# A change to a kernel

A Trainium2 kernel in raw Bass. Each change is traced through the code before it is run; then its result is given, and at the end why.

## The inputs

From the reference program:

~~~python
D_MODEL = 1024
BATCH = 1
SEQ = 1024
DEPTH = 1
MEM_LEN = 256
EXPAND = 2
D_MIX = EXPAND * D_MODEL
GLA_HEADS = 4
GLA_HEAD_K = 128
GLA_HEAD_V = 256
GLA_KEY_WIDTH = GLA_HEADS * GLA_HEAD_K
GLA_VAL_WIDTH = GLA_HEADS * GLA_HEAD_V
GLA_LOWRANK = 16
GLA_GATE_TAU = 16.0
HGRN_HEADS = 4
HGRN_HEAD_DIM = 128
HGRN_WIDTH = HGRN_HEADS * HGRN_HEAD_DIM
LB_FLOOR = 1e-30
XATTN_HEADS = 4
XATTN_HEAD_DIM = 128
XATTN_WIDTH = XATTN_HEADS * XATTN_HEAD_DIM
SPLIT_SIZES = (GLA_KEY_WIDTH, GLA_KEY_WIDTH, GLA_VAL_WIDTH, GLA_LOWRANK,
               HGRN_WIDTH, HGRN_WIDTH, HGRN_WIDTH,
               XATTN_WIDTH,
               D_MIX)
D_IN_PROJ = 6160
CHUNK = 16
NORM_EPS = 1e-6
GRID_W = 64
CTX_LEN = 256
N_MIXERS = 2
N_CONV_LAYERS = (DEPTH + N_MIXERS - 1) // N_MIXERS
N_DELTA_LAYERS = DEPTH // N_MIXERS
CONV_WIDTH = 31
DN_HEADS = 8
DN_HEAD_DIM = D_MODEL // DN_HEADS
DN_SHORT_CONV = 5
DN_CHUNK = 64
N_DIRS = 2
DN_QKV = 3 * D_MODEL
FFN_HIDDEN = 4 * D_MODEL
EPS = 1e-6
def setup_inputs(seed=0):
    out = dict(first_inputs(seed))
    for name, value in second_inputs(seed + 1).items():
        if name != "x":
            out[name + "_2"] = value
    return out
def setup_inputs(seed=0):
    import zlib
    import numpy as np
    out = dict(_drawn_inputs(seed))
    spreads = {}
    factors = {'gla_b_gate': 3.319,
     'norm1_g_2': 8.0,
     'norm2_g_2': 17.492,
     'final_g_2': 19.491,
     'conv_b_pw1_2': 8.0,
     'conv_b_dw_2': 8.0,
     'conv_ln_g_2': 23.051,
     'conv_ln_b_2': 23.63,
     'conv_b_pw2_2': 40.894}
    for name, (base, spread) in spreads.items():
        noise = np.random.default_rng([zlib.crc32(name.encode()), seed]).standard_normal(out[name].shape)
        drawn = base * np.exp(spread * noise) if base else spread * noise
        out[name] = __import__('jax').numpy.asarray(drawn.astype(out[name].dtype))
    for name, factor in factors.items():
        out[name] = (out[name] * factor).astype(out[name].dtype)
    return out
~~~

## The kernel

This version passes the check below. Parts that the changes do not touch are left out, as marked.

~~~python
from collections import Counter
from contextlib import ExitStack
import numpy as np
import concourse.bass as bass
from concourse import mybir
F32 = mybir.dt.float32
F32R = mybir.dt.float32r
U8 = mybir.dt.uint8
ALU = mybir.AluOpType
ACT = mybir.ActivationFunctionType
AXX = mybir.AxisListType.X
T = 1024
# ... lines 13 to 19 left out
NSEG = T // SEG
TAPS = 31
PAD = TAPS // 2
SEGP = SEG + 2 * PAD
NG = 4
GT = 4
HG = 8
NH = 2 * GT
NW = 4
# ... lines 29 to 35 stand in the diff
                "w2_out": 0.75},
        "pool": {"ptap": 1.45, "split": 2.5}}
AHEAD = 2.5
# ... lines 39 to 42 left out
VECS = [("norm_w", 8), ("b_gate", 4), ("gla_nw", 2), ("lb", 4), ("hgrn_nw", 1), ("mem_nw", 8), ("x_nw", 1),
        ("fin_w", 8), ("c", 8), ("b_mod", 48), ("n1", 8), ("n2", 8), ("fin_g", 8), ("b_pw1", 16),
        ("w_dw", 8 * TAPS), ("b_dw", 8), ("ln_g", 8), ("ln_b", 8), ("b_pw2", 8)]
# ... lines 46 to 50 left out
def unit_plan():
    plan = [("glr",)]
    for h in range(4):
        plan += [("gq", h), ("gk", h), ("gv", h, 0), ("gv", h, 1)]
        if h == 0:
            plan += [("mk", i) for i in range(4)] + [("mv", i) for i in range(4)]
    for p in range(2):
        for h in (2 * p, 2 * p + 1):
            plan += [("hq", h), ("hf", h)]
# ... lines 60 to 68 stand in the diff
    mlp = [[], []]
    for h in range(2):
        mlp[h] += [("w1", i, h) for i in range(GT)]
        for g in range(AHEAD_GROUPS):
            if g + 1 < AHEAD_GROUPS:
                mlp[h] += [("w1", (g + 1) * GT + i, h) for i in range(GT)]
            elif h:
                mlp[h] += [("w1", (g + 1) * GT + i, 2) for i in range(GT)]
            mlp[h] += [("w2", g, j, h) for j in range(4)]
    plan += [("pw2", f, 0) for f in range(8)] + mlp[0][:-4]
    plan += [("pw2", f, 1) for f in range(8)] + mlp[0][-4:] + mlp[1]
    for g in range(AHEAD_GROUPS, HG):
        if g + 1 < HG:
            plan += [("w1", (g + 1) * GT + i, 2) for i in range(GT)]
        plan += [("w2", g, j, 2) for j in range(4)]
    return plan
# ... lines 85 to 91 stand in the diff
        self.items, self.n = items, 0
class Plan:
    def __init__(self):
        self.order, self.nth, self.kinds = [], {}, Counter()
        self.use, self.uses, self.ended = {}, Counter(), {}
        self.square, self.before_conv, self.after_conv = {}, {}, set()
        self.now = {"pe": 0.0, "dve": 0.0, "pool": 0.0}
    def piece(self, kind, *a):
        for eng in ("dve", "pool"):
            if kind in COST[eng]:
                self.now[eng] = max(self.now[eng], 0 if kind in ("tap", "ptap") else self.now["pe"]) + COST[eng][kind]
        self.kinds[kind] += 1
        self.nth[(kind,) + a] = self.kinds[kind]
        self.order.append((kind,) + a)
    def take(self, ring, *name):
        bank = ring.items[ring.n % len(ring.items)]
        ring.n += 1
        self.uses[bank] += 1
        self.use[name] = (bank, self.uses[bank])
def make_plan():
    P = Plan()
    piece, take = P.piece, P.take
    G, S, O = Ring([0, 1, 2]), Ring([3, 4]), Ring([6, 7])
    n_units = len(UNITS)
    loaded, split, ended = [4], [0], P.ended
    at_unit = [0]
    now = P.now
    lanes = {"dve": [], "pool": []}
    hi_by, ahead = ["act"], [AHEAD]
    def u_split():
# ... lines 122 to 128 stand in the diff
        loaded[0] += 1
    def u_advance(j):
        while loaded[0] < min(n_units, j + NW) and loaded[0] - NW in ended:
            u_load()
# ... lines 133 to 138 stand in the diff
        u_advance(j)
        return j
    def u_done(j, *name):
        ended[j] = name
        u_advance(at_unit[0] - 1)
    bg, bg2 = [], []
    credit, rate, turn = [0.0], [0.5], [0]
    def tick(us):
        credit[0] += rate[0] * us
        while credit[0] >= 1.0 and (bg or bg2):
            credit[0] -= 1.0
            step()
        if not (bg or bg2):
            credit[0] = min(credit[0], 1.0)
        now["pe"] += us
        for lane in lanes:
            while lanes[lane] and now[lane] < now["pe"] + ahead[0]:
                lane_step(lane)
    def lane_add(lane, work):
        if not lanes[lane]:
            now[lane] = max(now[lane], now["pe"])
        lanes[lane].append(work)
    def lane_step(lane):
        try:
            next(lanes[lane][0])
        except StopIteration:
            lanes[lane].pop(0)
    def lanes_step():
        lane_step(min((x for x in lanes if lanes[x]), key=lambda x: now[x]))
# ... lines 168 to 175 left out
    def drain(upto=0):
        while len(bg) > upto:
            step()
        while bg2 and not upto:
            step_in(bg2)
# ... lines 181 to 189 left out
    def project(kind, out, n, before=None):
# ... lines 191 to 207 left out
    hi_by[0] = "pool"
# ... lines 209 to 212 left out
        for _ in range(4):
# ... lines 214 to 265 left out
        for _ in range(LATER[0]):
            yield
        piece("scale", n, hh)
        for _ in range(LATER[1]):
# ... lines 270 to 359 left out
    for h in range(4):
        if h:
            project(("gq", h), "q_out", h, lambda: drain(1))
# ... lines 363 to 377 left out
    for p in range(2):
        for i in range(2):
            n = 4 + 2 * p + i
            project(("hq", n - 4), "q_out", n, lambda: drain(1 if i == 0 else 0))
# ... lines 382 to 387 left out
    for h in range(4):
        project(("xq", h), "q_out", 8 + h, lambda: drain(1))
# ... lines 390 to 393 left out
    def oi_load(e):
# ... lines 395 to 477 left out
    drain()
# ... lines 479 to 485 left out
    B = Ring([0, 1, 2, 3, 4, 5])
# ... lines 487 to 498 left out
        for _ in range(WAIT[0] + h):
# ... lines 500 to 504 left out
        for _ in range(WAIT[1]):
# ... lines 506 to 524 left out
    drain()
    P.before_conv = {b: max((n for n in P.use if P.use[n][0] == b), key=lambda n: P.use[n][1]) for b in (4, 5)}
    B = Ring([0, 1, 2, 3])
# ... lines 528 to 550 left out
    def together(kinds, names):
        js = [u_get(*kind) for kind in kinds]
        for name in names:
            take(B, *name)
# ... lines 555 to 557 left out
    def own_norm(h):
        piece("r1_dg", h)
        for _ in range(8):
            yield
        take(S, "r1_row", h)
        piece("r1_row", h)
        for _ in range(3):
            yield
        for f in range(8):
            piece("pre", f, h)
            yield
    def means(h):
        take(S, "mean", h)
        left = list(range(8))
        while left:
            ready = [f for f in left if (f, h) in co_done and (now["pe"] > co_done[f, h] + LATE or len(co_done) == 8 + 8 * h)]
            if ready:
                f = min(ready, key=lambda f: co_done[f, h])
                left.remove(f)
                piece("mean", f, h, len(left))
                now["pe"] += 4 * PASS
            yield
    def normed(h):
        take(S, "ysum", h)
# ... lines 582 to 603 stand in the diff
            if f:
                piece("z_lo", h, f - 1)
            yield
        piece("z_lo", h, 7)
    def conv_norm(h):
        yield from means(h)
        yield from normed(h)
    hi_by[0] = "act"
    bg.append(between_blocks(1))
# ... lines 613 to 615 left out
    for h in range(2):
        for f in range(8):
            while not up_free[(8 * h + f) % 10]:
                lanes_step()
            up_free[(8 * h + f) % 10] = False
            if f == 0 and h == 0:
                names = [("pa", 0, 0), ("pg", 0, 0)]
                together(names, names)
            else:
# ... lines 625 to 641 stand in the diff
            for _ in range(taps.get(n, 0)):
                if lanes["dve"]:
                    lane_step("dve")
# ... lines 645 to 652 stand in the diff
        def done(f):
            piece("pw2", f, h)
# ... lines 655 to 660 left out
        for f in range(2, 8):
            if f == 7:
                ahead[0] = 0.0
            product("pw2", f, h)
            done(f)
        ahead[0] = AHEAD
    def before_mlp(h):
# ... lines 668 to 670 left out
        for _ in range(WAIT[2]):
# ... lines 672 to 709 left out
    while not all((f, 1) in co_done for f in range(8)):
        lanes_step()
    drain()
    B = Ring([0, 1, 2, 3, 4, 5])
# ... lines 714 to 716 left out
    drain()
# ... lines 718 to 722 left out
    def last_norm(h):
        for _ in range(WAIT[0] + h):
# ... lines 725 to 728 left out
        for _ in range(WAIT[2]):
# ... lines 730 to 732 left out
        for k in range(8):
            piece("final", h, k)
    for g in range(AHEAD_GROUPS, HG):
# ... lines 736 to 740 left out
        else:
            sq["last"] = {}
            out_pair("w2", "w2_out", g, 0, (4,))
            out_halves("w2", "w2_out", g, (4,), lambda: bg.append(last_norm(0)))
            drain()
            bg.append(last_norm(1))
            drain()
# ... lines 748 to 750 left out
class Signals(dict):
# ... lines 752 to 756 left out
class Waits:
    def __init__(self, eng):
        self.eng, self.seen = eng, {}
    def wait_ge(self, sem, count):
# ... lines 761 to 767 stand in the diff
        base = [16512]
        END = 229344
        def at(name, cols, dt, off):
            assert off + cols * size[dt] <= END, (name, off + cols * size[dt] - END)
            return nc.alloc_sbuf_tensor_at(name, [128, cols], dt, offset=off)
        def take(name, cols, dt=F32):
            o = base[0]
            base[0] += (cols * size[dt] + 31) // 32 * 32
            return at(name, cols, dt, o)
        P = make_plan()
        nth, use, ended = P.nth, P.use, P.ended
        sig = Signals(nc, es)
        BANKS = [es.enter_context(nc.psum_tensor(f"B{i}", [128, 512], F32))[:, :] for i in range(8)]
        full = [sig[f"full{i}"] for i in range(8)]
        taken = [sig[f"taken{i}"] for i in range(8)]
        K4 = 4096
        hb0 = base[0]
        HB = take("HB", 2 * 8 * T, F32R)
        WH = take("WH", NW * 1024, F32R)
        wl0 = base[0]
        WL = take("WL", NW * 1024, F32R)
        RAW = at("RAW", NW * 1024, F32, wl0)
# ... lines 790 to 797 left out
        x0 = base[0]
# ... lines 799 to 846 left out
        MV = at("MV", 1024, F32, o + 5 * K4)
        PP = at("PP", 768, F32, o + 6 * K4)
        PT = at("PT", 512, F32, o + 6 * K4 + 3072)
        sets = [[at(f"set{i}{n}", 1024, F32, res0 + (3 * i + a) * K4) for a, n in enumerate("qkg")] for i in range(2)]
        TB = at("TB", 1024, F32, res0 + 6 * K4)
        AB = at("AB", 1024, F32, res0 + 7 * K4)
# ... lines 853 to 856 left out
        def decay(n, l, hh):
            if l == 0:
                return half(sets[n % 2][2], hh)
            o = 512 * hh + sum(256 >> i for i in range(l - 1))
            return TB[:, o:o + (256 >> (l - 1))]
        xo = x0 + K4
        GA = [at(f"GA{i}", 1024, F32, xo + i * K4) for i in range(2)]
        OI = [at(f"OI{i}", 1024, F32, xo + (2 + i) * K4) for i in range(2)]
        MX = [(at(f"MXH{i}", 1024, F32R, xo + (4 + 2 * i) * K4), at(f"MXL{i}", 1024, F32R, xo + (5 + 2 * i) * K4))
              for i in range(NM_)]
        MACC = [at(f"MACC{i}", 512, F32, xo + 14 * K4 + i * 2048) for i in range(2)]
        MRAW = at("MODRAW", 1536, F32, xo + 14 * K4 + 4096)
        ACC = {1: at("ACC1", 1024, F32, xo + 2 * K4), 2: at("ACC2", 1024, F32, xo + 3 * K4)}
        SQ = {1: [at(f"SQP{i}", 512, F32, xo + i * 2048) for i in range(4)]}
        SQ[2] = SQ[1]
        DG = at("DG", 1024, F32, xo + 14 * K4)
        TM = [at(f"TM{i}", 512, F32, xo + 6 * K4 + i * 2048) for i in range(4)]
        UPW = NSEG // 2 * SEGP
# ... lines 875 to 891 stand in the diff
            return ACC[3][:, :] if which == 3 else cut(ACC[which], h)
        def seg(b):
# ... lines 894 to 896 left out
        def tap(f, h, k):
            return seg(up_of(f, h)[:, :])[:, :, k:k + SEG]
        def wcol(f, k):
            return vcol("w_dw", f * TAPS + k)
        FIN = [at(f"FIN{i}", 1024, F32, hb0 + i * K4) for i in range(8)]
        SQ[4] = [at(f"SQ4{i}", 512, F32, hb0 + i * 2048) for i in range(4)]
# ... lines 903 to 908 stand in the diff
        for p in P.order:
            if p[0] == "turn_o":
# ... lines 911 to 914 left out
        fin_n = {p[1:]: i for i, p in enumerate(p for p in P.order if p[0] == "rms")}
        def wait_full(w, *name):
            b, i = use[name]
            w.wait_ge(full[b], i)
        def wait_taken(w, *name):
            b, i = use[name]
# ... lines 921 to 927 stand in the diff
        def wait_x_done(w):
            w.wait_ge(sig["x_lo"], 8)
            w.wait_ge(sig["x_add0"], 3)
            w.wait_ge(sig["x_add1"], 3)
        def pe_program(pe):
            w = Waits(pe)
            def start(name, first=True):
# ... lines 935 to 937 left out
                if name in P.after_conv:
# ... lines 939 to 948 stand in the diff
                        w.wait_ge(sig["x_lo"], k + 1)
                    else:
                        w.wait_ge(sig[f"x_hi{k % 2}"], k // 2 + 1)
                else:
                    kind = {1: ("m1_hi", "m1_lo"), 2: ("z_hi", "z_lo"), 3: ("m2_hi", "m2_lo")}[gen][part]
                    w.wait_ge(sig[kind], nth[kind, h, k])
            def proj(j, k, nk, names):
# ... lines 956 to 958 left out
                for n, (a, part) in enumerate(((hi, 0), (hi, 1), (lo, 0))):
# ... lines 960 to 1086 left out
            def turn_o(n, hh, f):
# ... lines 1088 to 1129 left out
            def wo(j, k, nk, names, g, f):
# ... lines 1131 to 1177 left out
            def r1_row(h):
# ... lines 1179 to 1185 left out
            def ysum(f, h):
# ... lines 1187 to 1191 left out
                i.then_inc(done if f == 7 else sig["ysum"], 1)
            def ln_row(h):
                row(("ln_row", h), LNDG[h][:, :], "ln_r")
            work = dict(proj=proj, x_sum=x_sum, x_row=x_row, m_sum=m_sum, m_row=m_row, mk=mk, mv=mv, values=values,
# ... lines 1196 to 1200 left out
            for kind, *a in P.order:
                if kind in work:
                    work[kind](*a)
# ... lines 1204 to 1211 left out
        def wait_product(w, h):
            wait_full(w, "pg", 7, h)
        def wait_conv_over(w):
            w.wait_ge(sig["taps_end"], P.kinds["taps_end"])
            w.wait_ge(sig["ptap"], P.kinds["ptap"])
        def wait_mixers_done(w):
            wait_full(w, "turn_o", 11, 1, 0)
# ... lines 1219 to 1223 left out
        def set_free(w, n):
            if n < 2:
                wait_x_done(w)
            elif n < 10:
                wait_full(w, "o", n - 2, 7)
            else:
                wait_full(w, "x_score", n - 2, 7)
# ... lines 1231 to 1242 stand in the diff
        def wait_own_norm(w, f, h):
            w.wait_ge(sig["pre"], nth["pre", f, h])
        osq_n = {p[1:]: i + 1 for i, p in enumerate(p for p in P.order if p[0] in ("chunk", "x_value"))}
        added = {}
        for p in P.order:
            if p[0] == "sq_add":
                added.setdefault((p[1], p[3]), []).append(p[1:])
        pool_taps = [p[1:] for p in P.order if p[0] == "ptap"]
        def square_ready(w, which, f, h):
            if which < 3:
                wait_taken(w, "wo_out", 3, f, h)
                w.wait_ge(sig["mix_m"], nth["mix", 15, 1])
# ... lines 1255 to 1265 stand in the diff
                wait_taken(w, "w2_out", HG - 1, f, h)
        def act_program(ac):
# ... lines 1268 to 1270 left out
            def x_hi_lo(k):
                if k % 2 == 0:
                    w.wait_ge(sig[f"d_x{k}"], 16)
# ... lines 1274 to 1280 stand in the diff
            def x_square(k):
                w.wait_ge(sig[f"d_x{k}"], 16)
# ... lines 1283 to 1365 left out
            def chunk(n, c):
# ... lines 1367 to 1370 left out
                if n:
                    wait_full(w, "turn_o", n - 1, c // 4, 1 if n <= 4 else 0)
                copy(OSB[:, c * dv:(c + 1) * dv], BANKS[b][:, 0:dv]).then_inc(taken[b], 1)
                squares_of(n, c, dv)
            def turn_o(n, hh, f):
                b, i = use["turn_o", n, hh, f]
                m = ot_n[n, hh, f]
                wait_full(w, "turn_o", n, hh, f)
# ... lines 1379 to 1391 left out
            def x_value(n, t):
# ... lines 1393 to 1395 left out
                wait_full(w, "turn_o", n - 1, t // 4, 0)
# ... lines 1397 to 1414 left out
            def sq(which, f, h):
# ... lines 1416 to 1420 left out
                ac.activation(SQ[which][i][:, :], rh(f, h), ACT.Square, **kw).then_inc(sig["sq"], 1)
# ... lines 1422 to 1430 left out
            def m2_hi(h, k):
# ... lines 1432 to 1437 left out
                ac.activation(hb(0, k, h), TN[h][k % 2][:, :], ACT.Identity,
                              bias=modcol[:, 24 + k:25 + k]).then_inc(sig["m2_hi"], 1)
            def glu(f, h):
                b, i = use["pg", f, h]
                n = 8 * h + f
                wait_full(w, "pg", f, h)
# ... lines 1444 to 1448 left out
            def pre(f, h):
                if f == 7:
                    wait_taken(w, "r1_row", h)
                else:
                    w.wait_ge(sig["pre_x"], nth["pre", f, h] - h)
                w.wait_ge(sig["gbv"], 1)
# ... lines 1455 to 1461 stand in the diff
                    wait_out_product(w)
                ac.activation(seg(CO[h][f][:, :]), tap(f, h, 0), ACT.Identity, scale=wcol(f, 0),
                              bias=vcol("b_dw", f)).then_inc(sig["ptap0"], 1)
            def ptap(f, h, k):
                n = pool_taps.index((f, h, k))
                if n >= 2:
                    w.wait_ge(sig["ptap"], n - 1)
                ac.activation(seg(PR[n % 2][:, :]), tap(f, h, k), ACT.Copy, scale=wcol(f, k)).then_inc(sig["ptap_act"], 1)
            def ysq(f, h):
                if f == 7:
                    wait_taken(w, "mean", h)
# ... lines 1473 to 1479 stand in the diff
                    w.wait_ge(sig["ysum"], nth["ysum", f - 4, h] - h)
                ac.activation(YT[h][f % 4][:, :], CO[h][f][:, :], ACT.Square).then_inc(sig["ysq"], 1)
            def z_hi(h, f):
                c = CO[h][f][:, :]
                if f == 7:
                    wait_taken(w, "ln_row", h)
                else:
# ... lines 1487 to 1496 stand in the diff
                n = nth["hid", i, h]
# ... lines 1498 to 1503 left out
                if h:
# ... lines 1505 to 1511 stand in the diff
            work = dict(x_hi_lo=x_hi_lo, split=split, x_square=x_square, x_row=x_row, m_square=m_square, m_row=m_row,
                        mk_out=mk_out, mv_out=mv_out, gate_up=gate_up, gate_log=gate_log, gate_exp=gate_exp, v_out=v_out,
                        bounds=bounds, forget=forget, turn_k=turn_k, chunk=chunk, turn_o=turn_o, x_score=x_score,
                        x_turn=x_turn, x_value=x_value, silu_c=silu_c, mix=mix, sq_first=sq_first, sq=sq, m1_hi=m1_hi,
                        m2_hi=m2_hi, glu=glu, pre=pre, ptap0=ptap0, ptap=ptap, ysq=ysq, z_hi=z_hi, hid=hid)
            w.wait_ge(sig["d_vec"], 16)
            w.wait_ge(sig["d_ident"], 16)
            for kind, *a in P.order:
                if kind in work:
                    work[kind](*a)
        def dve_program(dv):
# ... lines 1523 to 1734 left out
            def sq_add(which, f, h):
# ... lines 1736 to 1741 left out
                tt(acc, acc, SQ[which][i][:, :], ALU.add).then_inc(sig["sq_add"], 1)
# ... lines 1743 to 1778 left out
            def m1_lo(h, k):
                w.wait_ge(sig["m1_hi"], nth["m1_hi", h, k])
                stt(hb(1, k, h), TM[(8 * h + k) % 4][:, :], modcol[:, k:k + 1], hb(0, k, h).bitcast(F32), ALU.add,
# ... lines 1782 to 1791 stand in the diff
                times_row(TN[h][k % 2][:, :], k, h, A2[:, k:k + 1], "n3_row", 8 * h + k, "m2_mul")
            def m2_lo(h, k):
                w.wait_ge(sig["m2_hi"], nth["m2_hi", h, k])
                stt(hb(1, k, h), TN[h][k % 2][:, :], modcol[:, 24 + k:25 + k], hb(0, k, h).bitcast(F32), ALU.add,
                    ALU.subtract).then_inc(sig["m2_lo"], 1)
            def glu(f, h):
                b, i = use["pa", f, h]
                n = 8 * h + f
                wait_full(w, "pa", f, h)
                wait_taken(w, "pg", f, h)
# ... lines 1802 to 1807 left out
            def tap_(f, h, k):
                n = nth["tap", f, h, k]
                acc, src = sums[k % 2], tap(f, h, k)
                if k == 0:
                    up_ready(w, f, h)
                if k < 2:
                    if n <= 2:
                        wait_taken(w, *P.before_conv[4 + k])
                    elif k == 0:
                        w.wait_ge(sig["tap"], n - 1)
                    else:
                        w.wait_ge(sig["taps_end"], nth["taps_end", f, h] - 1)
                    if k == 0:
                        i = ts(acc, src, wcol(f, 0), vcol("b_dw", f), ALU.mult, ALU.add)
                    else:
                        i = ts(acc, src, wcol(f, 1), None, ALU.mult)
                else:
                    w.wait_ge(sig["tap"], n - 2)
# ... lines 1826 to 1834 stand in the diff
                i.then_inc(sig["tap"], 1)
            def taps_end(f, h):
                co = CO[h][f][:, :]
                w.wait_ge(sig["tap"], nth["tap", f, h, TAPS - 1])
                tt(co, co, BANKS[5], ALU.add).then_inc(sig["taps_end"], 1)
            def r1_dg(h):
                w.wait_ge(sig["n1_pow"], 2 * h + 1)
                wait_out_product(w)
                if h:
                    wait_full(w, "r1_row", 0)
                tt(*spread_of(DGR[:, :], hs(R1, h), 4), ALU.mult).then_inc(sig["r1_dg"], 1)
            def pre(f, h):
                b, i = use["r1_row", h]
                wait_full(w, "r1_row", h)
# ... lines 1849 to 1860 left out
            def ln_r(h):
                b, i = use["ysum", h]
# ... lines 1863 to 1869 stand in the diff
                tt(*spread_of(LNDG[h][:, :], hs(RV, h), 4), ALU.mult).then_inc(sig["ln_r"], 1)
            def z_mul(h, f):
                b, i = use["ln_row", h]
                c = CO[h][f][:, :]
                wait_full(w, "ln_row", h)
                w.wait_ge(sig["ysq"], nth["ysq", f, h])
# ... lines 1876 to 1883 stand in the diff
                tt(GBV, modcol[:, 16:24], vcols("b_pw2", 8), ALU.mult).then_inc(sig["gbv"], 1)
            def a2():
# ... lines 1886 to 1894 left out
                stt(rh(f, h), BANKS[b], modcol[:, 16 + f:17 + f], rh(f, h), ALU.mult, ALU.add).then_inc(taken[b], 1)
            def n3_sum(h):
# ... lines 1897 to 1906 stand in the diff
                n = nth["hid", i, h]
                w.wait_ge(sig["hid_relu"], n)
# ... lines 1909 to 1928 left out
            def final(h, k):
# ... lines 1930 to 1932 left out
                stt(rh(k, h), rh(k, h), vcol("fin_g", k), BANKS[b], ALU.mult,
                    ALU.mult).then_inc(taken[b] if k == 7 else sig["final"], 1)
            work = dict(x_hi_lo=x_hi_lo, x_square=x_square, mask=mask, x_sum=x_sum, x_diag=x_diag, m_square=m_square,
# ... lines 1936 to 1939 left out
                        m1_lo=m1_lo, m2_mul=m2_mul, m2_lo=m2_lo, glu=glu, tap=tap_, taps_end=taps_end,
                        r1_dg=r1_dg, pre=pre, ysub=ysub, ln_r=ln_r, z_mul=z_mul, z_lo=z_lo, gbv=gbv, a2=a2, pw2=pw2, n3_sum=n3_sum, n3_row=n3_row, hid=hid,
                        w2_out=w2_out, n4_sum=n4_sum, n4_row=n4_row, final=final)
            w.wait_ge(sig["d_vec"], 16)
            w.wait_ge(sig["d_ident"], 16)
            for kind, *a in P.order:
                if kind in work:
                    work[kind](*a)
        def pool_program(po):
# ... lines 1949 to 1957 left out
            def x_square(k):
                if k % 2 and k > 1:
                    w.wait_ge(sig["x_sq"], k + 1)
                    if k > 3:
                        w.wait_ge(sig["x_add1"], k // 2 - 1)
# ... lines 1963 to 1974 stand in the diff
                root(xr_r, "x_pow")
# ... lines 1976 to 1998 left out
            def ptap(f, h, k):
                n = pool_taps.index((f, h, k))
# ... lines 2001 to 2007 left out
            def ln_r(h):
                wait_taken(w, "ysum", h)
# ... lines 2010 to 2016 left out
            work = dict(x_hi_lo=x_hi_lo, x_square=x_square, split=split, x_sum=x_sum, m_sum=m_sum, rms=rms, mix=mix,
# ... lines 2018 to 2021 left out
            for kind, *a in P.order:
                if kind in work:
                    work[kind](*a)
        def sp_program(sp):
            w = Waits(sp)
            def load_x(k):
                sp.dma_start(xr[k], xT[:, k, :]).then_inc(sig[f"d_x{k}"], 16)
# ... lines 2029 to 2035 stand in the diff
                wait_taken(w, "turn_o", n, hh, f)
                sp.dma_start(oscr[e, :, hh * 512:(hh + 1) * 512], OT[m % 4][:, :]).then_inc(sig[f"d_ot{m % 4}"], 16)
            def oi_load(e):
# ... lines 2039 to 2043 left out
                sp.dma_start(OI[e % 2][:, :], oscr[e, :, :]).then_inc(sig[f"d_oi{e % 2}"], 16)
            def mod_load(i):
# ... lines 2046 to 2049 left out
                sp.dma_start(MRAW[:, i % 3 * 512:i % 3 * 512 + 512], wmod[i, :, :]).then_inc(sig[f"d_mod{i % 3}"], 16)
            def res_load(f):
                wait_mixers_done(w)
                load_x(f)
            def final(h, k):
                if k == 7:
                    wait_taken(w, "n4_row", h)
# ... lines 2057 to 2063 stand in the diff
            load(0)
            load_x(1)
            load_x(2)
            load(1)
            for k in range(3, 8):
                load_x(k)
            sp.dma_start(mraw[:, :], memT).then_inc(sig["d_mem"], 16)
            load(2)
            sp.dma_start(mst[:, :], masks_d).then_inc(sig["d_mask"], 16)
            sp.dma_start(gupt[0:16, :], gup).then_inc(sig["d_gup"], 16)
            load(3)
            for kind, *a in P.order:
                if kind in work:
                    work[kind](*a)
# ... lines 2078 to 2080 left out
        def _(eng):
            pe_program(eng)
        @block.scalar
        def _(eng):
            act_program(eng)
        @block.vector
        def _(eng):
            dve_program(eng)
        @block.gpsimd
        def _(eng):
            pool_program(eng)
        @block.sync
        def _(eng):
            sp_program(eng)
def lay_out(inputs):
# ... lines 2096 to 2100 left out
    at = 0
# ... lines 2102 to 2107 left out
    wall = np.zeros((len(WALL), 128, 1024), np.float32)
# ... lines 2109 to 2117 left out
        elif n in ("gv", "hi"):
            t = cols(w_in, OFF[n] + u[1] * 256, 256, 4 * u[2], 4)
        elif n in OFF:
# ... lines 2121 to 2133 left out
        wall[i].reshape(t.shape)[...] = t
    wm = f["w_mod_2"][0]
    wmod = np.ascontiguousarray(wm.reshape(8, 128, 12, 512).transpose(2, 0, 1, 3)).reshape(96, 128, 512)
    def col(a):
        return a.reshape(-1, 128).T
    dw = f["conv_w_dw_2"][0].T.reshape(8, 128, TAPS).transpose(1, 0, 2).reshape(128, 8 * TAPS)
    parts = {"norm_w": f["norm_w"], "b_gate": f["gla_b_gate"], "gla_nw": f["gla_norm_w"], "lb": f["hgrn_lower_bounds"],
# ... lines 2141 to 2144 left out
    vecs = np.concatenate([dw if n == "w_dw" else col(parts[n]) for n, _ in VECS], axis=1)
    xT = f["x"][0].T.reshape(8, 128, T).transpose(1, 0, 2)
    memT = f["mem"][0].T.reshape(8, 128, 256).transpose(1, 0, 2).reshape(128, 2048)
# ... lines 2148 to 2154 left out
    arrays = {"wall": wall, "wmod": wmod, "xT": xT, "memT": memT, "vecs": vecs, "gup": f["gla_w_gate_up"][0],
              "ident": ident, "masks": masks}
    return {n: np.ascontiguousarray(a) for n, a in arrays.items()}
def kernel(**inputs):
    import concourse.bacc as bacc
    from concourse.bass_utils import run_bass_kernel_spmd
    nc = bacc.Bacc("TRN2", target_bir_lowering=False, num_devices=1)
    arrays = lay_out(inputs)
# ... lines 2163 to 2168 stand in the diff
~~~

## The check

Each version is built for the chip and then run in the instruction-level simulator with its race detector on. The run must end, and the outputs must be finite and agree with the reference within bounds. A version can fail by a data race, a semaphore race, a deadlock, NaN or inf, wrong values, a read of memory that it has not written, or a refusal by the build. The simulator fills memory that was never written with NaN and refuses most reads of bytes that still belong to an earlier tile.

## Change 1, to the kernel above

~~~diff
--- before.py
+++ after.py
@@ -29,7 +29,7 @@
 NM_ = 5
 RATE = [0.9, 1.1, 2.5, 2.2, 0.85]
 WAIT = [4, 11, 3]
-BY_POOL = (1, 5)
+BY_POOL = ((1, 3, 5), (1, 5))
 AHEAD_GROUPS = 4
 COST = {"dve": {"glu": 0.75, "tap": 0.69, "taps_end": 0.7, "ysub": 0.7, "ln_r": 0.8, "z_mul": 0.7, "z_lo": 0.7, "pre": 0.75,
                 "pw2": 0.75, "sq_add": 0.7, "m1_mul": 0.75, "m1_lo": 0.75, "m2_mul": 0.75, "m2_lo": 0.75, "hid": 1.4,
@@ -60,9 +60,13 @@
         plan += [("hi", p, 0), ("hi", p, 1)]
     plan += [("xq", h) for h in range(4)]
     plan += [("gate", e) for e in range(5)]
+    ahead = [("ahead", kind, f) for f in range(8) for kind in ("pa", "pg")]
     for g in range(NG):
-        plan += [("wo", g, j) for j in range(4)]
-        plan += [("gate", e) for e in range(4 * g + 5, min(4 * g + 9, 16))]
+        for u in [("wo", g, j) for j in range(4)] + [("gate", e) for e in range(4 * g + 5, min(4 * g + 9, 16))]:
+            plan.append(u)
+            if g < NG - 1 and ahead:
+                plan.append(ahead.pop(0))
+    assert not ahead
     for h in range(2):
         for f in range(8):
             plan += [("pa", f, h), ("pg", f, h)]
@@ -85,7 +89,12 @@
 UNITS = unit_plan()
 BY_TOKENS = ("pa", "pg", "pw2", "w1", "w2")
 def contents(unit):
-    return unit[:-1] if unit[0] in BY_TOKENS else unit
+    return unit[1:] if unit[0] == "ahead" else unit[:-1] if unit[0] in BY_TOKENS else unit
+def is_ahead(unit):
+    return unit[0] == "ahead"
+def is_split(unit):
+    return unit[0] in ("pa", "pg")
+AHEAD_UNITS = [u[1:] for u in UNITS if is_ahead(u)]
 WALL = list(dict.fromkeys(contents(u) for u in UNITS))
 class Ring:
     def __init__(self, items):
@@ -122,7 +131,8 @@
         q = split[0]
         while loaded[0] <= q:
             u_load()
-        piece("split", q, hi_by[0])
+        if not is_split(UNITS[q]):
+            piece("split", q, hi_by[0])
         split[0] += 1
     def u_load():
         piece("load", loaded[0])
@@ -133,6 +143,12 @@
         while split[0] < min(n_units, j + 3, loaded[0]):
             u_split()
     def u_get(*kind):
+        while is_ahead(UNITS[at_unit[0]]):
+            j = at_unit[0]
+            at_unit[0] += 1
+            u_advance(j)
+            piece("put_back", j)
+            ended[j] = ("put_back",)
         j = at_unit[0]
         assert UNITS[j] == kind, (UNITS[j], kind)
         at_unit[0] += 1
@@ -582,22 +598,17 @@
         for f in range(8):
             piece("ysub", f, h)
             piece("ysq", f, h)
-            if f:
-                piece("ysum", f - 1, h)
-            yield
-        if h == 0:
-            take(B, "r1_row", 0)
-            piece("r1_row", 0)
-            for f in range(8):
-                piece("pre", f, 0)
-        piece("ysum", 7, h)
-        yield
+            if f >= 3:
+                piece("ysum", f - 3, h)
+            yield
+        for f in range(5, 8):
+            piece("ysum", f, h)
+            yield
         piece("ln_r", h)
-        yield
-        yield
+        for _ in range(5):
+            yield
         take(S, "ln_row", h)
         piece("ln_row", h)
-        yield
         for f in range(8):
             piece("z_mul", h, f)
             piece("z_hi", h, f)
@@ -625,17 +636,18 @@
                 product("pa", f, h)
                 product("pg", f, h)
             piece("glu", f, h)
-            if f in BY_POOL:
+            if f in BY_POOL[h]:
                 lane_add("pool", conv_pool(f, h))
             else:
                 lane_add("dve", conv_dve(f, h))
             if f == 1 and not h:
                 drain()
                 piece("pads", 1)
-                piece("r1_dg", 0)
+            if f == 4 and not h:
+                drain()
+                bg.append(own_norm(0))
         if not h:
-            drain()
-            bg.append(means(0))
+            bg.append(conv_norm(0))
     def beside(work, taps):
         for n, _ in enumerate(work):
             now["pe"] = max(now["pe"], now["dve"])
@@ -645,8 +657,8 @@
     while not all((f, 0) in co_done for f in range(8)):
         lanes_step()
     while bg:
+        now["pe"] = max(now["pe"], now["dve"])
         step_in(bg)
-    beside(normed(0), {9: 2, 10: 1})
     sq["n"] = 0
     sq["last"] = {}
     def second_product(h):
@@ -761,7 +773,7 @@
         if self.seen.get(id(sem), 0) < count:
             self.eng.wait_ge(sem, count)
             self.seen[id(sem)] = count
-def build_program(nc, wall, wmod, xT, memT, vecs, gup, ident_d, masks_d, out, oscr):
+def build_program(nc, wall, wmod, xT, memT, vecs, gup, ident_d, masks_d, out, oscr, parts):
     es = ExitStack()
     with es:
         size = {F32: 4, F32R: 4, U8: 1}
@@ -875,17 +887,18 @@
         K2 = 2048
         SG = [at(f"SG{i}", 512, F32, x0 + i * K2) for i in range(2)]
         CO = [[at(f"CO{f}", 512, F32, x0 + (2 + f) * K2) for f in range(8)],
-              [at(f"COB{f}", 512, F32, hb0 + (8 + f) * K4 + K2) for f in range(8)]]
-        YT = [[at(f"YT{h}{i}", 512, F32, x0 + (10, 18)[h] * K2 + i * K2) for i in range(4)] for h in range(2)]
-        LNDG = [at(f"LNDG{h}", 512, F32, x0 + (14, 22)[h] * K2) for h in range(2)]
+              [at(f"COB{f}", 512, F32, x0 + 18 * K2 + (8 + f) % 10 * UPW * 4 if f not in BY_POOL[1] else
+                  x0 + 21 * K2 + 10 * UPW * 4 if f == BY_POOL[1][0] else hb0 + (8 + f) * K4 + K2) for f in range(8)]]
+        YT = [[at(f"YT{h}{i}", 512, F32, (x0 + (10 + i) * K2, hb0 + (4 + i) * K4 + K2)[h]) for i in range(4)] for h in range(2)]
+        LNDG = [at(f"LNDG{h}", 512, F32, (x0 + 14 * K2, hb0 + 3 * K4 + K2)[h]) for h in range(2)]
         RL = at("RL", 512, F32, x0 + 16 * K2)
         ACC[3] = at("ACC3", 512, F32, x0 + 17 * K2)
         UP = [at(f"UP{i}", UPW, F32, x0 + 18 * K2 + i * UPW * 4) for i in range(10)]
         PR = [at(f"PR{i}", 512, F32, x0 + 18 * K2 + 10 * UPW * 4 + i * K2) for i in range(2)]
         DGR = at("DGR", 512, F32, x0 + 20 * K2 + 10 * UPW * 4)
-        SQ[3] = [at(f"SQ3{h}{i}", 512, F32, (hb0 + (2 + i) * K4 + K2, x0 + (23 + i) * K2)[h]) for h in range(2) for i in range(2)]
-        TN = [[at(f"TN{h}{i}", 512, F32, (hb0 + i * K4 + K2, x0 + (25 + i) * K2)[h]) for i in range(2)] for h in range(2)]
-        DG3 = [at(f"DG3{h}", 512, F32, (hb0 + 4 * K4 + K2, x0 + 27 * K2)[h]) for h in range(2)]
+        SQ[3] = [at(f"SQ3{h}{i}", 512, F32, x0 + ((12, 23)[h] + i) * K2) for h in range(2) for i in range(2)]
+        TN = [[at(f"TN{h}{i}", 512, F32, x0 + ((10, 25)[h] + i) * K2) for i in range(2)] for h in range(2)]
+        DG3 = [at(f"DG3{h}", 512, F32, x0 + (14, 27)[h] * K2) for h in range(2)]
         HID = [[[at(f"HID{'HL'[part]}{i}{h}", 512, F32R, x0 + (h * 18 + 2 * i + part) * K2) for h in range(2)]
                 for part in range(2)] for i in range(NH)]
         def acc_of(which, h):
@@ -903,6 +916,13 @@
         ACC[4], DG4 = FIN[2], FIN[3]
         def slot(q):
             return slice(q % NW * 1024, q % NW * 1024 + 1024)
+        raw_n, parts_n, at_slot = {}, {}, Counter()
+        for q, u in enumerate(UNITS):
+            kind = "parts" if is_split(u) else "raw"
+            at_slot[kind, q % NW] += 1
+            (parts_n if is_split(u) else raw_n)[q] = at_slot[kind, q % NW]
+        back_n = {q: 1 + sum(is_ahead(UNITS[p]) for p in range(q % NW, q, NW)) for q, u in enumerate(UNITS) if is_ahead(u)}
+        back_of = {u[1:]: q for q, u in enumerate(UNITS) if is_ahead(u)}
         def generation(j):
             return {"pa": 1, "pg": 1, "pw2": 2, "w1": 3}.get(UNITS[j][0], 0)
         ot_n = {}
@@ -921,7 +941,9 @@
             w.wait_ge(taken[b], i)
         def wait_unit_read(w, q):
             name = ended[q]
-            if name[0] == "mv_end" and name[1] < 3:
+            if is_ahead(UNITS[q]):
+                w.wait_ge(sig[f"d_back{q % NW}"], 32 * back_n[q])
+            elif name[0] == "mv_end" and name[1] < 3:
                 w.wait_ge(sig["mv_unit"], name[1] + 1)
             else:
                 wait_full(w, *(("mv_out", 1) if name[0] == "mv_end" else name))
@@ -939,10 +961,16 @@
                     w.wait_ge(sig["taps_end"], P.kinds["taps_end"])
                 return BANKS[b], full[b]
             def weights(j):
-                w.wait_ge(sig[f"w_hi{j % NW}"], j // NW + 1)
+                if is_split(UNITS[j]):
+                    w.wait_ge(sig[f"d_hi{j % NW}"], 16 * parts_n[j])
+                else:
+                    w.wait_ge(sig[f"w_hi{j % NW}"], raw_n[j])
                 return WH[:, slot(j)], WL[:, slot(j)]
             def wait_low(j):
-                w.wait_ge(sig[f"w_lo{j % NW}"], j // NW + 1)
+                if is_split(UNITS[j]):
+                    w.wait_ge(sig[f"d_lo{j % NW}"], 16 * parts_n[j])
+                else:
+                    w.wait_ge(sig[f"w_lo{j % NW}"], raw_n[j])
             def wait_hb(gen, part, k, h):
                 if gen == 0:
                     if part:
@@ -1231,12 +1259,12 @@
         def up_ready(w, f, h):
             wait_taken(w, "pa", f, h)
         def last_tap(w, f, h):
-            if f in BY_POOL:
+            if f in BY_POOL[h]:
                 w.wait_ge(sig["ptap_act"], nth["ptap", f, h, TAPS - 1])
             else:
                 w.wait_ge(sig["tap"], nth["tap", f, h, TAPS - 1])
         def conv_done(w, f, h):
-            if f in BY_POOL:
+            if f in BY_POOL[h]:
                 w.wait_ge(sig["ptap"], nth["ptap", f, h, TAPS - 1])
             else:
                 w.wait_ge(sig["taps_end"], nth["taps_end", f, h])
@@ -1255,11 +1283,9 @@
                 w.wait_ge(sig["mix_lo"], nth["mix", 15, 1])
             elif which == 3:
                 w.wait_ge(sig["m1_lo"], 16)
+                w.wait_ge(sig["z_lo"], 8 * h + 8)
                 if h:
-                    wait_conv_over(w)
                     wait_full(w, "n3_sum", 0)
-                else:
-                    wait_product(w, 1)
                 wait_taken(w, "pw2", f, h)
             else:
                 wait_full(w, "hid", 4 * HG - 1, 1)
@@ -1274,7 +1300,7 @@
                     copy(hb(0, k), xr[k], scale=vcol("norm_w", k)).then_inc(sig["x_hi0"], 1)
             def split(q, by):
                 if by == "act":
-                    w.wait_ge(sig[f"d_raw{q % NW}"], 16 * (q // NW + 1))
+                    w.wait_ge(sig[f"d_raw{q % NW}"], 16 * raw_n[q])
                     if q >= NW:
                         wait_unit_read(w, q - NW)
                     copy(WH[:, slot(q)], RAW[:, slot(q)]).then_inc(sig[f"w_hi{q % NW}"], 1)
@@ -1455,7 +1481,7 @@
                 ac.activation(rh(f, h), rh(f, h), ACT.Identity, bias=GBV[:, f:f + 1]).then_inc(sig["pre"], 1)
             def ptap0(f, h):
                 up_ready(w, f, h)
-                if h:
+                if h and f != BY_POOL[1][0]:
                     wait_product(w, 1)
                 else:
                     wait_sums(w)
@@ -1473,7 +1499,7 @@
                 else:
                     w.wait_ge(sig["ysub"], nth["ysub", f, h] - h)
                 if h:
-                    wait_conv_over(w)
+                    wait_product(w, 1)
                 else:
                     wait_out_product(w)
                 if f >= 4:
@@ -1487,10 +1513,9 @@
                     w.wait_ge(sig["z_mul"], nth["z_mul", h, f] - h)
                 ac.activation(c, c, ACT.Silu, scale=vcol("ln_g", f), bias=vcol("ln_b", f)).then_inc(sig["z_silu"], 1)
                 w.wait_ge(sig["z_silu"], nth["z_hi", h, f])
+                wait_product(w, h)
                 if h:
-                    w.wait_ge(sig["m2_lo"], 8)
-                else:
-                    wait_product(w, 0)
+                    wait_full(w, "ln_row", 1)
                 copy(hb(0, f, h), c).then_inc(sig["z_hi"], 1)
             def hid(i, h):
                 b, u = use["hid", i, h]
@@ -1505,7 +1530,7 @@
                     w.wait_ge(sig["m2_lo"], 16)
                 else:
                     up_ready(w, 7, 1)
-                    w.wait_ge(sig["z_lo"], 8)
+                    w.wait_ge(sig["m2_lo"], 8)
                 if i >= NH:
                     wait_full(w, "w2_out", i // GT - 2, 7, h)
                 copy(HID[i % NH][0][h][:, :], BANKS[b]).then_inc(sig["hid_hi"], 1)
@@ -1782,10 +1807,7 @@
                     ALU.subtract).then_inc(sig["m1_lo"], 1)
             def m2_mul(h, k):
                 w.wait_ge(sig["a2"], 2)
-                if h:
-                    wait_conv_over(w)
-                else:
-                    wait_product(w, 1)
+                w.wait_ge(sig["z_lo"], 8 * h + 8)
                 if k >= 2:
                     w.wait_ge(sig["m2_lo"], 8 * h + k - 1)
                 wait_taken(w, "pw2", k, h)
@@ -1826,9 +1848,7 @@
                     out_ = acc
                     if k == TAPS - 1:
                         out_ = seg(CO[h][f][:, :])
-                        if h:
-                            wait_product(w, 1)
-                        else:
+                        if h == 0:
                             wait_sums(w)
                             wait_out_product(w)
                     i = stt(out_, src, wcol(f, k), acc, ALU.mult, ALU.add)
@@ -1863,7 +1883,7 @@
                 wait_full(w, "ysum", h)
                 ts(hs(RV, h), BANKS[b][:, 0:4], 1.0 / D, EPS, ALU.mult, ALU.add).then_inc(taken[b], 1)
                 if h:
-                    wait_conv_over(w)
+                    wait_product(w, 1)
                 else:
                     wait_out_product(w)
                 w.wait_ge(sig["ln_pow"], h + 1)
@@ -1876,8 +1896,7 @@
                 tt(c, c, BANKS[b], ALU.mult).then_inc(taken[b] if f == 7 else sig["z_mul"], 1)
             def z_lo(h, f):
                 w.wait_ge(sig["z_hi"], nth["z_hi", h, f])
-                if h == 0:
-                    wait_product(w, 0)
+                wait_product(w, h)
                 tt(hb(1, f, h), CO[h][f][:, :], hb(0, f, h).bitcast(F32), ALU.subtract).then_inc(sig["z_lo"], 1)
             def gbv():
                 wait_mod(w, 4, 5)
@@ -1897,10 +1916,7 @@
                 mean_plus_eps(hs(R3, h), ("n3_sum", h), slice(4 * h, 4 * h + 4), D)
             def n3_row(h):
                 w.wait_ge(sig["n3_pow"], h + 1)
-                if h:
-                    wait_conv_over(w)
-                else:
-                    wait_product(w, 1)
+                w.wait_ge(sig["z_lo"], 8 * h + 8)
                 tt(*spread_of(DG3[h][:, :], hs(R3, h), 4), ALU.mult).then_inc(sig["n3_row"], 1)
             def hid(i, h):
                 b, u = use["hid", i, h]
@@ -1963,12 +1979,12 @@
                     po.tensor_tensor(acc01[1][:, :], acc01[1][:, :], xsq[2 + k // 2 % 2][:, :], ALU.add).then_inc(sig["x_add1"], 1)
             def split(q, by):
                 raw, hi, lo = RAW[:, slot(q)], WH[:, slot(q)], WL[:, slot(q)]
-                w.wait_ge(sig[f"d_raw{q % NW}"], 16 * (q // NW + 1))
+                w.wait_ge(sig[f"d_raw{q % NW}"], 16 * raw_n[q])
                 if q >= NW:
                     wait_unit_read(w, q - NW)
                 if by == "pool":
                     po.tensor_scalar(hi, raw, 1.0, 0.0, ALU.mult, ALU.add).then_inc(sig[f"w_hi{q % NW}"], 1)
-                w.wait_ge(sig[f"w_hi{q % NW}"], q // NW + 1)
+                w.wait_ge(sig[f"w_hi{q % NW}"], raw_n[q])
                 po.tensor_tensor(lo, raw, hi.bitcast(F32), ALU.subtract).then_inc(sig[f"w_lo{q % NW}"], 1)
             def x_sum():
                 wait_taken(w, "x_sum")
@@ -2029,7 +2045,21 @@
             def load(q):
                 if q >= NW:
                     wait_unit_read(w, q - NW)
-                sp.dma_start(RAW[:, slot(q)], wall[WALL.index(contents(UNITS[q])), :, :]).then_inc(sig[f"d_raw{q % NW}"], 16)
+                if is_split(UNITS[q]):
+                    of = contents(UNITS[q])
+                    back = back_of[of]
+                    w.wait_ge(sig[f"d_back{back % NW}"], 32 * back_n[back])
+                    n = AHEAD_UNITS.index(of)
+                    sp.dma_start(WH[:, slot(q)], parts[n, 0, :, :]).then_inc(sig[f"d_hi{q % NW}"], 16)
+                    sp.dma_start(WL[:, slot(q)], parts[n, 1, :, :]).then_inc(sig[f"d_lo{q % NW}"], 16)
+                else:
+                    sp.dma_start(RAW[:, slot(q)], wall[WALL.index(contents(UNITS[q])), :, :]).then_inc(sig[f"d_raw{q % NW}"], 16)
+            def put_back(q):
+                n = AHEAD_UNITS.index(contents(UNITS[q]))
+                w.wait_ge(sig[f"w_hi{q % NW}"], raw_n[q])
+                sp.dma_start(parts[n, 0, :, :], WH[:, slot(q)]).then_inc(sig[f"d_back{q % NW}"], 16)
+                w.wait_ge(sig[f"w_lo{q % NW}"], raw_n[q])
+                sp.dma_start(parts[n, 1, :, :], WL[:, slot(q)]).then_inc(sig[f"d_back{q % NW}"], 16)
             def turn_o(n, hh, f):
                 m = ot_n[n, hh, f]
                 e = 2 * n + f if n < 4 else 4 + n
@@ -2057,7 +2087,7 @@
                 else:
                     w.wait_ge(sig["final"], 7 * h + k + 1)
                 sp.dma_start(out[k * 128:(k + 1) * 128, h * 512:(h + 1) * 512], rh(k, h)).then_inc(sig["d_out"], 16)
-            work = dict(load=load, turn_o=turn_o, oi_load=oi_load, mod_load=mod_load, res_load=res_load, final=final)
+            work = dict(load=load, put_back=put_back, turn_o=turn_o, oi_load=oi_load, mod_load=mod_load, res_load=res_load, final=final)
             sp.dma_start(ident[:, :], ident_d).then_inc(sig["d_ident"], 16)
             sp.dma_start(vec[:, :], vecs).then_inc(sig["d_vec"], 16)
             load_x(0)
@@ -2163,6 +2193,7 @@
     aps = [nc.dram_tensor(n, a.shape, mybir.dt.from_np(a.dtype), kind="ExternalInput").ap() for n, a in arrays.items()]
     out = nc.dram_tensor("outT", (D, T), F32, kind="ExternalOutput").ap()
     oscr = nc.dram_tensor("oscr", (16, 128, T), F32, kind="Internal").ap()
-    build_program(nc, *aps, out, oscr)
+    parts = nc.dram_tensor("parts", (len(AHEAD_UNITS), 2, 128, 1024), F32R, kind="Internal").ap()
+    build_program(nc, *aps, out, oscr, parts)
     r = run_bass_kernel_spmd(nc, [arrays], core_ids=[0])
     return np.ascontiguousarray(r.results[0]["outT"].T)[None]
~~~

### Trace

1. Hunks in order.
- `BY_POOL` becomes per half: (1,3,5) and (1,5).
- `unit_plan` puts 16 `("ahead", kind, f)` units among wo/gate units.
- `contents`, `is_ahead`, `is_split`, `AHEAD_UNITS`: naming of units.
- `u_split` skips the split piece for pa/pg; `u_get` consumes ahead units and emits `put_back`.
- `normed`: ysum lags by 3, the r1_row/pre block goes; `own_norm(0)` enters bg at f == 4; `conv_norm(0)` enters bg; `beside(normed(0), ...)` goes.
- Buffers: COB, YT[1], LNDG[1], SQ3, TN, DG3 move.
- `raw_n`, `parts_n`, `back_n`; semaphores `d_back`, `d_hi`, `d_lo`; waits on `w_hi`, `w_lo`, `d_raw` recounted.
- Waits swapped in square_ready, ptap0, ysq, z_hi, hid, m2_mul, tap, ln_r, z_lo, n3_row.
- SP `load`/`put_back`; DRAM `parts` of shape (16, 2, 128, 1024) F32R.

2. Does the plan place all 16 ahead units? g=0: 4 wo + gates 5..8 = 8 units, each followed by one ahead. g=1 gives 8 more. That is 16 by the end of g=1, so `assert not ahead` holds. The order is pa0, pg0, pa1, and so on.
WALL is `dict.fromkeys(contents(u))`: `("ahead","pa",0)` gives `("pa",0)`, as does `("pa",0,h)`. So one entry serves both, and lay_out still finds a unit named pa.

3. Counts. `raw_n[q]` counts non-split units on slot q%4 up to q, including ahead ones, which are raw-loaded and split. `d_raw` rises by 16 per raw load, `w_hi` and `w_lo` by 1 per split. For the first four q the counts are 1. `parts_n` counts pa/pg units per slot, and `d_hi`, `d_lo` rise 16 each. `back_n[q]` is 1 + earlier ahead units on that slot, each adding 32. With q stepping by NW from q % NW the sum excludes q itself. The values agree.

4. Could `d_back` reach 32·n by a mixture of DMAs? Slot s, ahead units q1 < q2: the put_back of q2 waits `w_hi` at raw_n[q2], that split needs the raw load of q2's slot, and any load at q+4 waits `wait_unit_read(q)`, which for an ahead unit is 32·back_n. Ahead units alternate with wo/gate units, so within the run they occupy alternate indices, and slot neighbours four apart are both ahead. Load q+4 waits for all 32 of q, so the two put_backs of q+4 come afterwards. The two DMAs of one put_back share a semaphore, but only the full 32 is awaited. Closed.

5. Is SP blocked in program order? `put_back(j)` is emitted after `u_advance(j)`. In `u_advance`, loading needs `loaded[0] - NW in ended`; `ended[j]` is set after the piece, so load j+4 comes later in SP's order than put_back j. `u_load` itself emits `load` without that guard when called by u_split, but `split[0] < min(n_units, j+3, loaded[0])` keeps u_split inside what is loaded.
Is unit j split before its put_back? `u_advance(j)` splits up to min(j+3, loaded), and unit j must be loaded. Load j needs j-4 ended. At an ahead unit j, j-1 was obtained by u_get; j-4 is either ahead (ended) or a wo/gate unit taken earlier. Before the change `u_get(j)` needed the same. For ahead at j, the consumption occurs at the u_get of j+1, when j-1 may not be done but j-4 normally is.
Wo units: four `wo` per g with ahead between: wo0, a, wo1, a, wo2, a, wo3, a. `together`-style use could hold several units at once. If a group holds wo0 while getting wo1 and wo2, wo2 is index 4 from wo0, and its load needs wo0 ended. The wo code is left out, as is u_get's tail. The lines that decide it are not printed.

6. Last trips before the first pa/pg pair: g=2, 3 have no ahead units. For the first `together(kinds)` with pa0, pg0, `is_ahead` is false there. After the last unit, `at_unit[0]` would index past UNITS only on a u_get beyond the end, which does not occur.

7. Load of split units: SP waits `d_back` for its source, then writes WH and WL of the slot. Are the old contents read? `wait_unit_read(q-NW)` covers PE's reads of the slot. WH/WL of q-4 were written by ACT/Pool splits or, where q-4 is itself a pa/pg unit, by SP's loads; PE waited for either before its reads, so the order is transitive.
RAW overlays WL at `wl0`: a raw load at q writes WL's bytes after q-4 was read by PE; for an ahead q-4, after both put_backs landed. For q-4 split, PE's product is waited by `wait_full(ended)`. The Pool's `lo` overwrites RAW in place, with `w_hi` waited first so that ACT's read is over. For put_back: hi is DMA'd after `w_hi`, lo after `w_lo`. The next load writes RAW = WL after 32, and the split of q+4 writes WH only after `wait_unit_read`. Closed.
Types: WH and `parts` are both F32R, so no cast on SP; F32R is a 4-byte copy.

8. PE: `weights(j)` waits 16·parts_n, `wait_low` the `d_lo` count. Second half (pa, f, 1) reloads from `parts`; pw2 units follow and use raw again, with `raw_n` skipping split ones. For q following a split unit on its slot, `d_raw` counts only raw loads. Consistent.

9. Space. The COB choice for f=0,2,3,4,6,7: `x0 + 18*K2 + (8+f)%10*UPW*4`, i.e. inside UP[(8+f)%10], the very UP that f, half 1 reads. CO[1][f] is the destination of the last tap while UP[(8+f)%10] is the source of that tap. Is the 512-wide write into a buffer of UPW = NSEG/2·SEGP safe? The final `stt(out_, src, ...)` reads `seg(UP)[:, :, 30:30+SEG]` and writes CO from UP's start. Element (s, t) is read at s·SEGP + 30 + t and written at s·SEG + t, always lower. With SEGP = SEG + 30, the read index exceeds the write index by 30 + 30s. An ascending stream therefore reads an element before a write reaches it. `stt` has two tensor inputs (src in SBUF, acc in a PSUM bank); the Trainium skill gives `tensor_tensor` no 2-port mode, and a PSUM operand excludes it. A read at least 30 elements ahead is safe.

10. But who else reads UP[(8+f)%10] after that? Last-tap order: for half 1, sums[0] and sums[1] are banks 4 and 5; out_ appears only at k = TAPS-1 = 30 (even). Tap k=29 reads the same UP on DVE. k=30 waits `tap` ≥ n-2, so tap n-1 (k=29) may lack a semaphore observation when k=30 writes CO over UP. Tap 29 reads UP at indices from 29 up; tap 30 writes from 0 up. Does anything order tap 29's reads before tap 30's writes? On one engine, in queue order, VectorE is strict FIFO and its next operation does not start until the pipe empties unless it starts earlier unheld; no wait orders the two. A write-after-read on one in-order engine is not the stale read hazard the Trainium skill warns of, which is read-after-write.

11. Other users: `pads` writes zero edges of UP; `up_free` and `last_tap` guard glu reuse: UP of n=8+f, f=2.. is index (8+f)%10 for n 10..15, i.e. 0..5; n=8, 9 use 8, 9. After half 1 no later glu reuses 0, 2, 3, 4, 5; indices for f=0,2,3,4,6,7 are 8,0,1,2,4,5. n=8 is UP[8], and nothing follows n=15. So no later glu overwrites COB. `wait_product(w,1)` was removed from the tap: it guarded HB bytes, and COB no longer lies in HB there.

12. Pool ones: f=1 at `x0 + 21*K2 + 10*UPW*4`, right after DGR (20·K2 + ...), f=5 at `hb0 + 13*K4 + K2`. ptap0 for f=1 takes `wait_sums` rather than the product. Is that address free of earlier users? Both PR and DGR lie below it. The region above may hold other tensors: `wait_sums` is unprinted, while CO[0] and PR at x0 use the same guard. Does 21·K2+10·UPW·4+2048 exceed the allotment? UPW = NSEG/2·SEGP with SEG not printed; for SEG=64, UPW = 8·94 = 752 and 10·752·4 = 30080. The end is 22·2048 + 30080 = 75136 bytes from x0, just past xo+14·K4 = 61440 + MACC's 4096 + MODRAW's 6144 = 71680. xo = x0 + 4096, so MODRAW ends at x0 + 4096 + 57344 + 4096 + 6144 = 71680. COB1 starts at 43008 + 30080 = 73088. It lies past MODRAW; what lies there is in unprinted lines, and `at` asserts only END.

13. HB aliasing. YT[1] at hb0+(4+i)·K4+K2, LNDG[1] at hb0+3·K4+K2: the second halves of hi tiles 3..7. ysq(h=1) and ln_r now wait `wait_product(1)`, so pg(7,1) is over. COB5 is at tile 13's second half, guarded by ptap0's `wait_product(1)`.
z_hi(1, f) writes hb(0,f,1). Tiles 4..7 hold YT, read by ysum; `wait_full(ln_row, 1)` implies ysums were done and LNDG read. z_lo(1, f) writes hb(1,f,1) = tile 8+f, where COB5 sits in tile 13: for f=5 that is in place, reading CO and writing the same bytes. Exact overlap elementwise; z_hi(1,5) has read it before. Source and destination coincide, but this was so before.

14. HB reading by pw2(h=0): it reads z of half 0, first halves of tiles, while half 1 writes go to second halves. Fine.

15. TN, SQ3, DG3 for h=0: TN0 at x0+10,11·K2 = YT[0][0..1], SQ30 at 12, 13 = YT[0][2..3], DG30 at 14 = LNDG[0]. Their users wait `z_lo` ≥ 8, after ln_row read LNDG and ysum read YT. For h=1: SQ at 23, 24, TN 25, 26, DG 27·K2, inside UP: 18·K2 + 10240 to +20480. With UPW·4 = 3008 that is UP[3] (9024) to UP[6] (21056): COB in UP[4] (f=6) and UP[5] (f=7) at 12032 and 15040. The wait is `z_lo` ≥ 16, so COB has been consumed by z_lo(1,7). Closed.

16. HID: half 0 lies at x0 + (2i+part)·K2, up to 16·K2, half 1 from 18·K2. hid(0) used to wait `z_lo` 8 and up_ready; now `m2_lo` ≥ 8, which covers TN0. SQ30 at 12, 13 and DG30 at 14: m2 needs n3_row, which needs all squares added. Closed. Hid half 1 waits `m2_lo` 16, covering COB.

17. Is `z_lo` counted in order? z_lo(0,*) and z_lo(1,*) are DVE in plan order, h=0 first, so 8·h+8 holds. z_hi for h=0 waits `wait_product(w,0)`, pg(7,0).

18. conv_norm(0) now runs in bg during half 1's pa/pg, behind own_norm(0) in the same bg list. ACT `pre` waits `pre_x ≥ nth["pre"] - h`, `wait_taken(r1_row)`; order own_norm(0) first, conv_norm(0) second in one list. r1_row moves from ring B to S ([3,4] earlier, its definition for this stage left out). In `means`, `len(co_done) == 8 + 8*h`: with h=0 running while half 1 convs finish, `len(co_done)` may pass 8. Does the loop stall? The other disjunct, `now["pe"] > co_done + LATE`, advances through ticks and through `now["pe"] = max(now["pe"], now["dve"])` in the while-bg loop. After lanes empty with now["pe"] short of co_done + LATE on the Pool lane, progress depends on `now["pe"]`; but the loop runs right after f = 7, h = 0/1 with at most the first half finished plus some of the second.

19. 

That stall needs its code place. The loop is printed at `while bg: now["pe"] = max(...); step_in(bg)` following `while not all((f, 0) in co_done ...)`, placed after both halves' pa/pg. Its printed position is after all 32 units have been issued. By then ticks have carried `now["pe"]` past the 16 units of half 1, while the Pool lane's three half-0 convolutions cost about 30·1.45 = 43.5 each. The slots themselves need f=3 of half 0 freed (`up_free`) before n=13 is issued. So `means(0)` has its elements ready by the PE clock, and a planning stall is not shown.

20. Back to step 10: k=30 waits only `tap` ≥ n-2, so tap 29 is ordered by DVE's queue alone, although k=0 and k=1 do wait for the same engine's readers of banks 4 and 5. The Trainium skill calls VectorE's queue strict FIFO and names only a same-engine read-after-write as unsafe. Tap 29's smallest read index at a position also stays ahead of tap 30's writes. This remains the weakest order in the change.

21. Weighing. Counts, DRAM round trip, slot reuse and most of the moved buffers close on printed lines. The riskiest new access is COB inside its own UP: within tap 30 the 30-element lead in `tap(f, h, k)` with `CO` at UP's start closes it, and against tap 29 there is only queue order. The forecast is a pass. A data race on that overlap is the main alternative, and the unprinted occupant of the bytes above DGR comes next.

Verdict before the run: it passes the check (chance of passing: 63 in 100).

### Result

The version was refused by the build.

~~~text
ValueError: only gpsimd can initiate dmas that cast (dtypes that differ, or float32r to float32r), but attempted to cast in_=AP(tensor=SBTensorHandle(name='WH_50', shape=VecI64([128, 4096]), dtype=dt.float32r, base_partition=0, manual_sbuf_range=(82048, 98432), manual_base_name='WH', donated_from=None), offset=3072, ap=[[4096, 128], [1, 1024]], const_val=None, runtime_checks=(), dep_tracking_offset=None) to out=AP(tensor=DRamTensorHandle(name='parts', shape=VecI64([16, 2, 128, 1024]), dtype=dt.float32r, base_partition=0, manual_sbuf_range=None, manual_base_name=None, donated_from=None), offset=0, ap=[[1024, 128], [1, 1024]], const_val=None, runtime_checks=(), dep_tracking_offset=None)
  line 2122, in build_program: @block.sync
  line 2124, in _: sp_program(eng)
  line 2107, in sp_program: work[kind](*a)
  line 2060, in put_back: sp.dma_start(parts[n, 0, :, :], WH[:, slot(q)]).then_inc(sig[f"d_back{q % NW}"], 16)
~~~

## Why change 1 failed

Another version passed the same check. Against the failing version:

~~~diff
--- before.py
+++ after.py
@@ -1844,7 +1844,7 @@
                     else:
                         i = ts(acc, src, wcol(f, 1), None, ALU.mult)
                 else:
-                    w.wait_ge(sig["tap"], n - 2)
+                    w.wait_ge(sig["tap"], n - 1 if h and k == TAPS - 1 else n - 2)
                     out_ = acc
                     if k == TAPS - 1:
                         out_ = seg(CO[h][f][:, :])
@@ -2050,16 +2050,16 @@
                     back = back_of[of]
                     w.wait_ge(sig[f"d_back{back % NW}"], 32 * back_n[back])
                     n = AHEAD_UNITS.index(of)
-                    sp.dma_start(WH[:, slot(q)], parts[n, 0, :, :]).then_inc(sig[f"d_hi{q % NW}"], 16)
-                    sp.dma_start(WL[:, slot(q)], parts[n, 1, :, :]).then_inc(sig[f"d_lo{q % NW}"], 16)
+                    sp.dma_start(WH[:, slot(q)].bitcast(F32), parts[n, 0, :, :]).then_inc(sig[f"d_hi{q % NW}"], 16)
+                    sp.dma_start(WL[:, slot(q)].bitcast(F32), parts[n, 1, :, :]).then_inc(sig[f"d_lo{q % NW}"], 16)
                 else:
                     sp.dma_start(RAW[:, slot(q)], wall[WALL.index(contents(UNITS[q])), :, :]).then_inc(sig[f"d_raw{q % NW}"], 16)
             def put_back(q):
                 n = AHEAD_UNITS.index(contents(UNITS[q]))
                 w.wait_ge(sig[f"w_hi{q % NW}"], raw_n[q])
-                sp.dma_start(parts[n, 0, :, :], WH[:, slot(q)]).then_inc(sig[f"d_back{q % NW}"], 16)
+                sp.dma_start(parts[n, 0, :, :], WH[:, slot(q)].bitcast(F32)).then_inc(sig[f"d_back{q % NW}"], 16)
                 w.wait_ge(sig[f"w_lo{q % NW}"], raw_n[q])
-                sp.dma_start(parts[n, 1, :, :], WL[:, slot(q)]).then_inc(sig[f"d_back{q % NW}"], 16)
+                sp.dma_start(parts[n, 1, :, :], WL[:, slot(q)].bitcast(F32)).then_inc(sig[f"d_back{q % NW}"], 16)
             def turn_o(n, hh, f):
                 m = ot_n[n, hh, f]
                 e = 2 * n + f if n < 4 else 4 + n
@@ -2193,7 +2193,7 @@
     aps = [nc.dram_tensor(n, a.shape, mybir.dt.from_np(a.dtype), kind="ExternalInput").ap() for n, a in arrays.items()]
     out = nc.dram_tensor("outT", (D, T), F32, kind="ExternalOutput").ap()
     oscr = nc.dram_tensor("oscr", (16, 128, T), F32, kind="Internal").ap()
-    parts = nc.dram_tensor("parts", (len(AHEAD_UNITS), 2, 128, 1024), F32R, kind="Internal").ap()
+    parts = nc.dram_tensor("parts", (len(AHEAD_UNITS), 2, 128, 1024), F32, kind="Internal").ap()
     build_program(nc, *aps, out, oscr, parts)
     r = run_bass_kernel_spmd(nc, [arrays], core_ids=[0])
     return np.ascontiguousarray(r.results[0]["outT"].T)[None]
~~~

The builder refuses the first `put_back` transfer, `sp.dma_start(parts[n, 0, :, :], WH[:, slot(q)])`. `WH` is taken as F32R and `parts` is created with `F32R`. The message prints offset=3072, slot 3, and target offset 0, so n = 0: the first ahead unit.

The deciding rule is in the message, "only gpsimd can initiate dmas that cast (dtypes that differ, or float32r to float32r)", and the Trainium skill's page on DMA agrees. A float32r source is read as float32, so a float32r destination always casts, and casting belongs to DMAs issued from GpSimd. Equal dtypes on both ends therefore still make a cast here.

The `WL` copy in `put_back` and the two loads from `parts` into `WH` and `WL` have the same float32r destination. By the same rule they would be refused too; the build stopped before reaching them (not run).

The repair makes `parts` F32 and gives the SBUF side of all four transfers `.bitcast(F32)`. Each is then float32 to float32. This cures it: the split has already produced the values in `WH` and `WL`, and the copies only move bytes. The change added these transfers; `oscr` in the passing kernel is F32. The repair's other hunk, the longer wait in `tap_` at `k == TAPS - 1` of the second half, plays no part in the refusal.

On a chip. The build refuses this version, so no program exists and nothing reaches a chip.

The trace in hindsight. Step 7 is wrong: "WH and `parts` are both F32R, so no cast on SP; F32R is a 4-byte copy." It assumed that equal dtypes and equal width mean a plain copy. The Trainium skill's DMA page lists the float32r destination as always casting and keeps casts to GpSimd.

The printed lines sufficed: `WH = take("WH", NW * 1024, F32R)`, the `parts` line ending in `F32R`, and `sp.dma_start` in both `load` and `put_back`. Among the other SP transfers, `RAW` from `wall`, `OI` from `oscr` and `MRAW` from `wmod` name SBUF tensors printed as F32; these four are the ones printed with a float32r end.

Step 21 then counted the "DRAM round trip" as closed, resting on step 7. Steps 10 and 20 let tap 29 against tap 30 close on queue order alone. The build ended before any race check, so that question is not run and this result does not confirm it. The passing version does not rest on queue order there: its tap 30 of the second half waits for `tap` at n - 1. Step 5 is also wrong that `u_get`'s tail is left out: the diff and the lines `u_advance(j)` and `return j` print it whole.

To carry over. When a change adds a DMA issued from SP whose destination is float32r, check the dtype rule even if both ends match: a float32r destination counts as a cast and only GpSimd may issue it, so issue the DMA from GpSimd or, for copies between SBUF and an Internal DRAM tensor such as `parts` here, view both sides as float32.
